# A change to a kernel

A Trainium2 kernel in raw Bass. Each change is traced through the code before it is run; then its result is given, and at the end why.

## The inputs

From the reference program:

~~~python
D_MODEL = 1024
BATCH = 1
SEQ = 256
DEPTH = 1
GLA_HEADS = 4
GLA_DK = 64
GLA_DV = 128
GLA_GATE_RANK = 16
GLA_GATE_TEMP = 16.0
GLA_CHUNK = 64
SWA_HEADS = 8
SWA_KV_HEADS = 2
SWA_HEAD_DIM = 64
SWA_WINDOW = 128
SWA_BLOCK = 128
PEER_HEADS = 8
PEER_N_KEYS = 128
PEER_N_EXPERTS = PEER_N_KEYS * PEER_N_KEYS
PEER_QUERY_DIM = 256
PEER_TOPK = 16
PEER_TOKEN_BLOCK = 128
RMS_EPS = 1e-6
GLA_QK_WIDTH = GLA_HEADS * GLA_DK
GLA_WIDTH = GLA_HEADS * GLA_DV
SWA_WIDTH = SWA_HEADS * SWA_HEAD_DIM
SWA_KV_WIDTH = SWA_KV_HEADS * SWA_HEAD_DIM
MIX_WIDTH = GLA_WIDTH + SWA_WIDTH
IN_WIDTH = 2 * GLA_QK_WIDTH + GLA_WIDTH + GLA_GATE_RANK + GLA_WIDTH + SWA_WIDTH + 2 * SWA_KV_WIDTH
DEPTH_2 = 2
N_HEADS = 8
HEAD_DIM = D_MODEL // N_HEADS
Q_LORA = 256
KV_LORA = 128
IDX_HEADS = 8
IDX_DIM = 64
IDX_TOPK_MAX = 256
N_KV_GROUPS = 2
HEADS_PER_GROUP = N_HEADS // N_KV_GROUPS
CMP_LEN = 32
CMP_STRIDE = 16
CMP_HID = 256
SLC_BLK = 64
N_SLC_MAX = 16
WIN = 512
D_FF = 4 * D_MODEL
Q_BLK = 128
def setup_inputs(seed=0):
    out = dict(first_inputs(seed))
    for name, value in second_inputs(seed + 1).items():
        if name != "x":
            out[name + "_2"] = value
    return out
def setup_inputs(seed=0):
    import zlib
    import numpy as np
    out = dict(_drawn_inputs(seed))
    spreads = {}
    factors = {'norm2_g': 3.291,
     'b_gla_alpha': 2.944,
     'gla_norm_g': 3.818,
     'swa_norm_g': 3.269,
     'g_attn_2': 2.708,
     'g_mlp_2': 15.709,
     'a_g_q_lat_2': 3.11,
     'a_g_kv_lat_2': 8.0,
     'a_g_k_idx_2': 3.164,
     'g_kv_shared_2': 200.0,
     'cmp_pos_k_2': 28.37,
     'g_final_2': 175.449,
     'cmp_pos_v_2': 64.0}
    for name, (base, spread) in spreads.items():
        noise = np.random.default_rng([zlib.crc32(name.encode()), seed]).standard_normal(out[name].shape)
        drawn = base * np.exp(spread * noise) if base else spread * noise
        out[name] = __import__('jax').numpy.asarray(drawn.astype(out[name].dtype))
    for name, factor in factors.items():
        out[name] = (out[name] * factor).astype(out[name].dtype)
    return out
~~~

## The kernel

This version passes the check below. Parts that the changes do not touch are left out, as marked.

~~~python
from contextlib import ExitStack
import concourse.bass as bass
from concourse import mybir
ALU = mybir.AluOpType
ACT = mybir.ActivationFunctionType
F32 = mybir.dt.float32
BF16 = mybir.dt.bfloat16
F32R = mybir.dt.float32r
U32 = mybir.dt.uint32
I32 = mybir.dt.int32
AX = mybir.AxisListType.X
P = 128
T = 256
TT = T // P
D = 1024
C = D // P
# ... lines 17 to 19 left out
GH, GK, GV, CHUNK, SUB = 4, 64, 128, 64, 16
# ... lines 21 to 24 left out
SH, SD = 8, 64
PH, NKEY, TOPK = 8, 128, 16
NH, HD = 8, 128
IH, IDIM, ITOP = 8, 64, 64
QL = 256
NB = 32
CL, CS, NCMP = 32, 16, 15
HID = 256
FF = 4096
BROW = 384
# ... lines 35 to 42 left out
MOD = 6 * C
ARING = 4
# ... lines 45 to 65 left out
BODY = 8
_COLS = [("b_ada", 48), ("n1", 8), ("n2", 8), ("b_alpha", 2), ("gla_g", 4), ("swa_g", 4), ("fin", 8),
         ("attn", 16), ("mlp", 16), ("q_lat", 2), ("kv_lat", 1), ("k_idx", 1), ("kv_sh", 8), ("fin2", 8),
         ("pos_k", 32), ("pos_v", 32)]
COL, _n = {}, 0
for _name, _k in _COLS:
    COL[_name] = _n
    _n += _k
NCOL = _n
NORMS = ["n1", "gla", "swa", "n2", "fin", "attn0", "lat", "mlp0", "attn1", "mlp1", "fin2"]
NORM = {n: i + 1 for i, n in enumerate(NORMS)}
def attention_units():
    units = [("swa", tt, j + 4 * half, 0, True, True) for tt in range(TT) for j in range(4) for half in range(2)]
    units += [("dsa", tt, h, 0, True, True) for tt in range(TT) for h in range(NH)]
    units += [("nsa", tt, h, b, b == 0, b == 1) for tt in range(TT) for h in range(NH) for b in range(2)]
    return units
UNITS = attention_units()
SPAN = {k: (min(i for i, u in enumerate(UNITS) if u[0] == k), 1 + max(i for i, u in enumerate(UNITS) if u[0] == k))
        for k in ("swa", "dsa", "nsa")}
# ... lines 85 to 91 stand in the diff
peer_read split_hi split_lo split_lo_pool x_hi x_split slice_hi slice_lo act_f32 act_hi gate_logits gates_exp lists_ready
lists_psum lists_copied ones_set onehots products combined weighted acc_done x_ready widx_psum
widx_copied rel_psum rel_relu rel_added causal_done relb_spread row_psum row_copied row_stored bias_loaded
bias_ready q_copied qabs_copied ckv_psum ckv_copied act_tiles hs_ready windows_ready hid_gelu hid_psum
hid_copied hid_spread kc_copied vc_ready gate_psum gate_exp cmp_psum cmp_shifted cmp_exp cmp_ready cmp_t
cmp_t_copied out_ready out_stored""".split()
def build(nc, xT_d, c_d, cols_d, ada_d, weights_d, small_d, alpha_d, keys_d, relb_d, onehot_d, sinks_d, out_d):
    ctx = ExitStack()
    with ctx:
# ... lines 101 to 112 left out
        s = {n: ctx.enter_context(nc.semaphore(n)) for n in SEMS}
        slot_full = [ctx.enter_context(nc.semaphore(f"slot_full{k}")) for k in range(RING)]
        ada_full = [ctx.enter_context(nc.semaphore(f"ada_full{k}")) for k in range(ARING)]
        ring = sb("ring", [P, RING, D])
        ring_lo = sb("ring_lo", [P, RING, D], F32R, where["ring"])
        ring_hi = sb("ring_hi", [P, 2, D], F32R)
        big = sb("big", [P, NKEY, T])
        XT = sb("XT", [P, C, T])
        Xh, Xl = sb("Xh", [P, C, T], F32R), sb("Xl", [P, C, T], F32R)
        scr = sb("scr", [P, 2 * D])
        sq = sb("sq", [P, C, T])
        R = sb("R", [P, 3 * T])
# ... lines 125 to 129 left out
        cols = sb("cols", [P, NCOL])
        mod = sb("mod", [P, 48])
        gain = sb("gain", [P, 2 * C])
        eps = sb("eps", [P, 1])
        stats = sb("stats", [P, 16])
        sinks = sb("sinks", [P, SH])
# ... lines 136 to 158 left out
        HTf = area("front", C, T)
        keysT = area("front", 2 * P)
        brow = area("front", NH, BROW)
        early = brow.rearrange("p a b -> p (a b)")
        Rg, Psw = early[:, 0:D], early[:, D:D + 4 * 288].rearrange("p (a b) -> p a b", b=288)
        aring = area("front", ARING, D)
        cs = area("front", D)
        walr = area("front", C, 16)
        walpha = area("front", 256)
# ... lines 168 to 189 left out
        relb = area("front", 8)
        oneh = area("front", BROW)
        relb_all = area("front", NH, P)
# ... lines 193 to 196 left out
        qi, qa = area("back", 4, T), area("back", NH, T)
# ... lines 198 to 202 left out
        KV = area("back", 12, T)
# ... lines 204 to 207 left out
        hx = area("back", 2, NH, 16)
        kc = area("back", 2 * NCMP)
        vcz = area("back", NH, P)
        gates = area("back", TT, 24)
        cmask, cbias = area("back", TT, 16), area("back", TT, 16)
        blk = area("back", NH)
        cS, cP = area("back", TT * NH, 16), area("back", TT * NH, 16)
        cst = area("back", 4, TT * NH)
# ... lines 216 to 220 left out
        pacc = ctx.enter_context(nc.psum_tensor("pacc", [P, C, T], F32))
        paccf = pacc[:, :, :].rearrange("p a b -> p (a b)")
        pu = ctx.enter_context(nc.psum_tensor("pu", [P, 2, 512], F32))
        pm = ctx.enter_context(nc.psum_tensor("pm", [P, 512], F32))
        pn = ctx.enter_context(nc.psum_tensor("pn", [P, 512], F32))
        iota_ps = paccf[:, 3 * 512:3 * 512 + P]
        row_dram = nc.dram_tensor("bias_row", (NH, P, BROW), F32, kind="Internal").ap()
        def slot(n):
            return ring[:, n % RING, :]
        def column(name, i=0):
            return cols[:, COL[name] + i:COL[name] + i + 1]
        def strided(view, dims):
            a = view.ap
            return bass.AP(tensor=view.tensor, offset=view.offset, ap=[list(a[0])] + [list(d) for d in dims])
        def spread(keys):
            a = keys.ap
# ... lines 237 to 242 stand in the diff
            return (paccf[:, 0:T], paccf[:, 1024:1024 + T])[k % 2] if k < GATED_FROM + GROUPS else (pm, pn)[k % 2][:, 0:T]
        def turned_psum(u):
            return paccf[:, (512, 1536)[u % 2]:(512, 1536)[u % 2] + T]
        def out_psum(w, rows):
            return paccf[rows, (1024, 0)[w % 2]:(1024, 0)[w % 2] + P]
# ... lines 248 to 251 left out
        halves = (slice(0, 512), slice(512, D))
        def split_high(act, name, k, g=None):
            n = SLOT[name] + k
            act.wait_ge(slot_full[n % RING], tick(g, BODY // RING * 16, 16 * (n // RING + 1)))
            act.wait_ge(s["slots_used"], tick(g, BODY, n - 1))
            for half in halves:
                nc.scalar.activation(ring_hi[:, n % 2, half], ring[:, n % RING, half], ACT.Copy).then_inc(s["split_hi"], 1)
        def split_low(eng, api, name, k, g=None):
            n = SLOT[name] + k
            for j, half in enumerate(halves):
                eng.wait_ge(s["split_hi"], tick(g, 2 * BODY, 2 * (SPLIT[name] + k) + j + 1))
                api.tensor_tensor(ring_lo[:, n % RING, half], ring[:, n % RING, half],
                                  ring_hi[:, n % 2, half], ALU.subtract).then_inc(s[LOW[name][0]], 1)
# ... lines 265 to 271 stand in the diff
                    sp.wait_ge(s["slots_used"], g * RING + (k + 1 - RING))
                    sp.dma_start(ring[:, k, :], weights_d[bass.ds(g * RING + k, 1), :, :].rearrange("a p n -> (a p) n"))\
                        .then_inc(slot_full[k], 16)
            sp.wait_ge(s["out_ready"], 1)
            sp.dma_start(out_d, sq[:, :, :].rearrange("p a b -> p (a b)")).then_inc(s["out_stored"], 16)
            sp.wait_ge(s["out_stored"], 16)
        @block.gpsimd
        def _(pool):
            n = [0]
            def step(ins):
                n[0] += 1
                ins.then_inc(s["chain_pool"], 1)
# ... lines 284 to 289 stand in the diff
                                         pattern=[[-1, P]], channel_multiplier=1))
            for half in range(2):
                m = mask64[half * 64:half * 64 + 64, :]
                step(nc.gpsimd.affine_select(out=m, in_=m, compare_op=ALU.is_ge, fill=0.0, base=0, pattern=[[1, CHUNK]],
                                             channel_multiplier=-1))
            step(nc.gpsimd.iota(iota_p, pattern=[[1, P]], base=0, channel_multiplier=0))
            step(nc.gpsimd.iota(iota_i, pattern=[[1, T]], base=-P, channel_multiplier=-1))
            step(nc.gpsimd.tensor_copy(iota[:, :], iota_p))
            step(nc.gpsimd.tensor_copy(ndist, iota_i))
            step(nc.gpsimd.affine_select(out=ndist, in_=ndist, compare_op=ALU.is_ge, fill=NEG, base=P,
# ... lines 300 to 306 stand in the diff
                        .then_inc(ada_full[k], 16)
            pool.wait_ge(s["x_split"], 2 * XSPLIT["w_out"] + 2)
            nc.gpsimd.memset(big[:, GATED_FROM:NKEY, :], 1.0).then_inc(s["ones_set"], 1)
            pool.wait_ge(s["slots_used"], SLOT["peer_q"])
            for i in range(2 * PH):
                split_low(pool, nc.gpsimd, "peer_q", i)
            with pool.Fori(0, NKEY // BODY) as g:
# ... lines 314 to 316 left out
            pool.wait_ge(s["row_stored"], 16)
            for h in range(NH):
                src = bass.AP(tensor=row_dram.tensor, offset=h * P * BROW + P - 1, ap=[[BROW - 1, P], [1, T]])
                pool.dma_start(Bt[:, h, :], src).then_inc(s["bias_loaded"], 16)
            pool.dma_start(small, small_d[:, :, 16:48]).then_inc(s["bias_loaded"], 16)
# ... lines 322 to 325 left out
            step(nc.gpsimd.affine_select(out=blk, in_=blk, compare_op=ALU.is_ge, fill=0.0, base=0,
                                         pattern=[[-16, NH]], channel_multiplier=1))
            step(nc.gpsimd.affine_select(out=blk, in_=blk, compare_op=ALU.is_ge, fill=0.0, base=15,
                                         pattern=[[16, NH]], channel_multiplier=-1))
            pool.wait_ge(s["bias_loaded"], 16 * (NH + 1))
            nc.gpsimd.affine_select(out=Bt, in_=Bt, compare_op=ALU.is_ge, fill=NEG, base=P,
                                    pattern=[[0, NH], [-1, T]], channel_multiplier=1).then_inc(s["bias_ready"], 1)
            pool.wait_ge(s["bias_ready"], 1)
            for tt in range(TT):
                n_key = (tt + 1) * P
                pool.wait_ge(s["rel_added"], NH * (tt + 1))
# ... lines 337 to 342 left out
        def _(pe):
            mm = nc.tensor.matmul
            def wait_slot(n):
                pe.wait_ge(slot_full[n % RING], 16 * (n // RING + 1))
            def project(n, e, rhs):
                wait_slot(n)
                if e >= 2:
                    pe.wait_ge(s["evacs"], e - 1)
# ... lines 351 to 353 left out
                last.then_inc(s["slots_used"], 1)
            def project_tokens(n, e, lhs):
                wait_slot(n)
                pe.wait_ge(s["evacs"], e - 1)
# ... lines 358 to 361 left out
                last.then_inc(s["slots_used"], 1)
            def norm_sum(k, chunks=C):
                pe.wait_ge(s["squares"], k)
                for c in range(chunks):
                    last = mm(pn[:, 0:T], ones[:, :], sq[:, c, :], start=(c == 0), stop=(c == chunks - 1))
                last.then_inc(s["sums"], 1)
            def split_ready(name, k, half, g):
                sem, before = LOW[name]
                pe.wait_ge(s[sem], tick(g, 2 * BODY, 2 * (before + k) + half + 1))
# ... lines 371 to 374 left out
            def up_slot(name, k, e, g, per_round, x=None):
                n = SLOT[name] + k
                pe.wait_ge(s["evacs"], tick(g, per_round, e - 1))
# ... lines 378 to 383 left out
                last.then_inc(s["slots_used"], 1)
            def down_slot(name, k, xh, xl, g):
# ... lines 386 to 390 left out
                last.then_inc(s["slots_used"], 1)
            def attend(kind, query, keys, values, extra=None):
                u0, u1 = SPAN[kind]
                def scores(u):
                    if u >= 4:
                        pe.wait_ge(s["att_biased"], u - 3)
                    mm(score_psum(u)[:, 0:keys_of(u)], query(u), keys(u), start=True, stop=True)\
# ... lines 398 to 407 left out
                def products(u):
# ... lines 409 to 418 left out
                    for k, (v, p) in enumerate(pairs):
                        last = mm(out, v, p, start=(k == 0 and UNITS[u][4]), stop=(k == len(pairs) - 1 and UNITS[u][5]))
                    last.then_inc(s["att_pv"], 1)
                for step in range(u0, u1 + 3):
                    if step < u1:
                        scores(step)
                    if u0 <= step - 2 < u1:
# ... lines 426 to 442 stand in the diff
                project(SLOT["w_in"] + i, USE["w_in"] + i, HTf)
                if i == 0:
                    pe.wait_ge(s["alr_copied"], 1)
                    for hp in range(HP):
                        last = mm(pn[:, hp * T:(hp + 1) * T], walpha[0:16, hp * P:(hp + 1) * P], alr[0:16, :],
                                  start=True, stop=True)
                    last.then_inc(s["z_psum"], 1)
            for i in range(13, 18):
                project_tokens(SLOT["w_in"] + i, USE["w_in"] + i, HTf)
            pe.wait_ge(s["gla_ops"], 1)
            pe.wait_ge(s["consts_made"], 1)
            def keys_at(h):
                return slice((h % 2) * 64, (h % 2) * 64 + 64)
            for h in range(GH):
                for c in range(NCHUNK):
                    for i in range(NSUB):
# ... lines 459 to 461 left out
                        last = mm((pm, pn)[h % 2][rows, col:col + SUB],
# ... lines 463 to 465 left out
            for hp in range(HP):
                for tt in range(TT):
                    last = nc.tensor.transpose(paccf[:, 512 + (hp * TT + tt) * P:512 + (hp * TT + tt + 1) * P],
# ... lines 469 to 471 left out
            for c in range(3):
                for h in range(GH):
                    rows = slice((c % 2) * 64, (c % 2) * 64 + 64)
                    base = 1024 + (c % 2) * 512 + (c // 2) * 256 + (h // 2) * GV
                    last = mm(paccf[keys_at(h), base:base + GV], klT[rows, h // 2, c // 2, keys_at(h)],
# ... lines 477 to 479 left out
            for h in range(GH):
                for c in range(NCHUNK):
                    rows = slice((c % 2) * 64, (c % 2) * 64 + 64)
                    base = (h * 2 + c // 2) * CHUNK
                    last = mm((pm, pn)[c % 2][:, base:base + CHUNK], vg[rows, c // 2, h, :],
# ... lines 485 to 496 left out
            mm(pn[:, :], ones[:, :], sq[:, 2:4, :], start=True, stop=True).then_inc(s["sums"], 1)
            pe.wait_ge(s["roots"], NORM["gla"])
# ... lines 499 to 510 left out
            pe.wait_ge(s["normed"], NORM["swa"])
# ... lines 512 to 514 left out
            pe.wait_ge(s["normed"], NORM["n2"])
            def key_scores(i):
                pe.wait_ge(s["evacs"], USE["peer_q"] + i + 1)
# ... lines 518 to 571 left out
            pe.wait_ge(s["normed"], NORM["attn0"])
            for i in range(4):
                project(SLOT["a_in"] + i, USE["a_in"] + i, HTb)
            pe.wait_ge(s["bias_loaded"], 16 * (NH + 1))
# ... lines 576 to 584 left out
            mm(pm[:, :], ones[:, :], sq[:, 2:4, :], start=True, stop=True).then_inc(s["sums"], 1)
            pe.wait_ge(s["normed"], NORM["lat"])
            for i in range(2):
# ... lines 588 to 593 left out
                last.then_inc(s["slots_used"], 1)
            n, e = SLOT["q_idx"], USE["q_idx"]
            wait_slot(n)
            pe.wait_ge(s["evacs"], e)
# ... lines 598 to 601 left out
            last.then_inc(s["slots_used"], 1)
# ... lines 603 to 610 left out
            last.then_inc(s["slots_used"], 1)
            pe.wait_ge(s["evacs"], e + 2)
# ... lines 613 to 629 left out
            last.then_inc(s["slots_used"], 1)
            for i in range(C):
                up_slot("a_o", i, USE["a_o"] + i, None, 0, "a_o" if i == 0 else None)
            def mlp(name):
                norm_sum(NORM[name])
                pe.wait_ge(s["normed"], NORM[name])
# ... lines 636 to 653 left out
            for kv in range(2):
                for i in range(8):
# ... lines 656 to 660 left out
                    last.then_inc(s["slots_used"], 1)
# ... lines 662 to 677 left out
            last.then_inc(s["slots_used"], 1)
# ... lines 679 to 686 left out
            pe.wait_ge(s["evacs"], USE["b_o"])
# ... lines 688 to 713 left out
        def _(act):
            n = [0]
            def step(ins):
                n[0] += 1
                ins.then_inc(s["chain_act"], 1)
                act.wait_ge(s["chain_act"], n[0])
            def f(out, in_, func, **k):
                return nc.scalar.activation(out, in_, func, **k)
            def squares(src, dst):
                f(dst, src, ACT.Square).then_inc(s["squares"], 1)
            def root(k, width=D):
                act.wait_ge(s["sums"], k)
                f(R[:, 0:T], pn[:, 0:T], ACT.Sqrt, scale=1.0 / width, bias=eps[:, 0:1]).then_inc(s["roots"], 1)
            def x_high(x, j):
                f(Xh[:, 4 * j:4 * j + 4, :], x, ACT.Copy).then_inc(s["x_hi"], 1)
# ... lines 729 to 731 left out
            def evac(n_slot, dst, src, **k):
                act.wait_ge(s["slots_used"], n_slot + 1)
                f(dst, src, k.pop("func", ACT.Copy), **k).then_inc(s["evacs"], 1)
            def attend(kind, out_of):
                u0, u1 = SPAN[kind]
                Sx, Px, PTx = (Ssw, Psw, PTsw) if kind == "swa" else (Sb, Pb, PTb)
                def exps(u):
# ... lines 739 to 742 left out
                    f(Px[:, u % 4, 0:wid], Sx[:, u % 4, 0:wid], ACT.Exp, bias=stats[:, u % 4:u % 4 + 1],
                      accum_out=stats[:, 4 + u % 4:5 + u % 4]).then_inc(s["att_exp"], 1)
                def copies(u):
# ... lines 746 to 748 left out
                    f(PTx[:, u % 2, 0:keys_of(u)], turned_psum(u)[:, 0:keys_of(u)],
                      ACT.Copy).then_inc(s["att_copied"], 1)
                def outs(u):
                    if UNITS[u][5]:
                        rows, dst = out_of(u)
                        w = OUTNO[u]
                        act.wait_ge(s["att_pv"], u + 1)
                        f(dst, out_psum(w, rows), ACT.Copy)\
                            .then_inc(s["att_out"], 1)
                for st in range(u0, u1 + 4):
                    if st < u1:
                        exps(st)
                    if u0 <= st - 2 < u1:
# ... lines 762 to 787 stand in the diff
            for i in range(18):
                e = USE["w_in"] + i
                src = entry(e)
                n_slot = SLOT["w_in"] + i
                if i < 2:
                    evac(n_slot, qg[:, i, :], src, scale=float(GK) ** -0.5)
                elif i < 4:
                    evac(n_slot, kg[:, i - 2, :], src)
                elif i < 8:
                    evac(n_slot, rs[:, i - 4, :], src, func=ACT.Silu)
                elif i < 12:
                    evac(n_slot, qs[:, i - 8, :], src, scale=float(SD) ** -0.5)
                elif i == 12:
                    evac(n_slot, ks, src)
                elif i < 17:
                    evac(n_slot, vg[:, :, i - 13, :], src.rearrange("p (a b) -> p a b", a=TT))
                else:
                    evac(n_slot, vs, src.rearrange("p (a b) -> p a b", a=TT))
            act.wait_ge(s["ex_ready"], 1)
            inv = 1.0 / GATE_TEMP
            f(zb, B, ACT.Exp, scale=inv)
            f(eqp, eqp, ACT.Exp, scale=inv)
            f(ebl, ebl, ACT.Exp, scale=inv)
            f(eb, strided(B[:, 0, CHUNK - 1:CHUNK], [[CHUNK, HP * NCHUNK]]), ACT.Exp, scale=inv)
            f(kp, kp, ACT.Exp, scale=inv).then_inc(s["ex_done"], 1)
            act.wait_ge(s["kl_psum"], 1)
            f(klT, paccf[:, 512:1024].rearrange("p (a b c) -> p a b c", a=HP, b=TT), ACT.Copy).then_inc(s["kl_copied"], 1)
            act.wait_ge(s["intra_psum"], 1)
            for par in range(2):
                dst = og.rearrange("p h (a b t) -> p h a b t", a=2, b=2)[:, :, :, par, :]
                last = f(dst, (pm, pn)[par][:, :].rearrange("p (h a t) -> p h a t", h=GH, a=2), ACT.Copy)
# ... lines 819 to 822 left out
            act.wait_ge(s["row_stored"], 16)
            f(Rg[:, 0:512], pm[:, :], ACT.Sqrt, scale=1.0 / GV, bias=eps[:, 0:1])
            f(Rg[:, 512:1024], pn[:, :], ACT.Sqrt, scale=1.0 / GV, bias=eps[:, 0:1]).then_inc(s["roots"], 1)
# ... lines 826 to 836 left out
            act.wait_ge(s["normed"], NORM["swa"])
# ... lines 838 to 845 left out
            act.wait_ge(s["normed"], NORM["n2"])
# ... lines 847 to 863 left out
            act.wait_ge(s["row_stored"], 16)
            def expert_tile(k, g=None):
                act.wait_ge(s["slots_used"], tick(g, BODY, SLOT["peer_u"] + k + 1))
                dst = big[:, k, :] if g is None else big[:, bass.ds(g * BODY + k, 1), :]
                f(dst, entry(USE["peer_u"] + k), ACT.Gelu).then_inc(s["evacs"], 1)
            def gated_tile(k, place, g=None):
                act.wait_ge(s["slots_used"], tick(g, BODY, SLOT["peer_u"] + k + 1))
                act.wait_ge(s["weighted"], tick(g, BODY, k - GATED_FROM + 1))
                f(place, entry(USE["peer_u"] + k), ACT.Gelu).then_inc(s["evacs"], 1)
            def value_slice(k, g=None):
                src = big[:, k, :] if g is None else big[:, bass.ds(g * BODY + k, 1), :]
                f(vh[:, k % 2, :], src, ACT.Copy).then_inc(s["slice_hi"], 1)
# ... lines 876 to 917 left out
            act.wait_ge(s["evacs"], USE["a_in"] + 4)
# ... lines 919 to 922 left out
            f(wi, pm[:, 0:TT * IH].rearrange("p (a b) -> p a b", a=TT), ACT.Copy,
              scale=float(IH) ** -0.5 * float(IDIM) ** -0.5).then_inc(s["widx_copied"], 1)
            act.wait_ge(s["sums"], NORM["lat"])
            f(R[:, 0:T], pn[:, 0:T], ACT.Sqrt, scale=1.0 / QL, bias=eps[:, 0:1])
            f(R[:, T:3 * T], pm[:, :], ACT.Sqrt, scale=1.0 / P, bias=eps[:, 0:1]).then_inc(s["roots"], 1)
            for i in range(2):
                act.wait_ge(s["slots_used"], SLOT["uq"] + i + 1)
                last = f(qT[:, 4 * i:4 * i + 4, :], pacc[:, 4 * i:4 * i + 4, :], ACT.Copy)
            last.then_inc(s["q_copied"], 1)
            act.wait_ge(s["slots_used"], SLOT["q_idx"] + 1)
            for j in range(2):
                f(qi[:, 2 * j:2 * j + 2, :], pu[:, (USE["q_idx"] + j) % 2, :].rearrange("p (a b) -> p a b", a=2), ACT.Copy)\
                    .then_inc(s["evacs"], 1)
            act.wait_ge(s["ckv_psum"], 1)
            f(ckvT, pn[:, 0:T].rearrange("p (a b) -> p a b", a=TT), ACT.Copy).then_inc(s["ckv_copied"], 1)
            act.wait_ge(s["slots_used"], SLOT["uk"] + 1)
            f(qa, pacc[:, :, :], ACT.Copy, scale=float(HD) ** -0.5).then_inc(s["qabs_copied"], 1)
# ... lines 940 to 947 left out
            act.wait_ge(s["slots_used"], SLOT["uv"] + 1)
# ... lines 949 to 951 left out
            def mlp(name, x_no, tiles):
# ... lines 953 to 955 left out
                act.wait_ge(s["normed"], NORM[name])
                both_high(HTb)
                def hidden_tile(k, g=None):
                    j, done = k % 4, (k // BODY) * 4 + k % 4
                    act.wait_ge(s["slots_used"], tick(g, BODY, SLOT[name] + k + 1))
                    f(relu_t[:, j, :], entry(USE[name] + j), ACT.Relu).then_inc(s["evacs"], 1)
                    act.wait_ge(s["evacs"], tick(g, 4, USE[name] + done + 1))
                    f(act_t[:, j, :], relu_t[:, j, :], ACT.Square).then_inc(s["act_f32"], 1)
                    act.wait_ge(s["act_f32"], tick(g, 4, tiles + done + 1))
                    f(act_h[:, j, :], act_t[:, j, :], ACT.Copy).then_inc(s["act_hi"], 1)
# ... lines 966 to 989 left out
            act.wait_ge(s["normed"], NORM["attn1"])
            both_high(HTb)
            for kv in range(2):
                act.wait_ge(s["slots_used"], SLOT[("w1k", "w1v")[kv]] + 8)
                f(hgelu[0:2 * NCMP, kv, :], (pm, pn)[kv][0:2 * NCMP, 0:HID], ACT.Gelu_apprx_tanh).then_inc(s["hid_gelu"], 1)
            act.wait_ge(s["hid_psum"], 1)
            f(hid.rearrange("p a b c -> p (a b) c"),
              paccf[:, 0:P].rearrange("p (a c) -> p a c", c=32)[:, :, 0:2 * NCMP], ACT.Copy).then_inc(s["hid_copied"], 1)
            act.wait_ge(s["slots_used"], SLOT["w2"] + 1)
            f(kc, pm[:, 64:64 + 2 * NCMP], ACT.Copy).then_inc(s["kc_copied"], 1)
# ... lines 1000 to 1006 left out
            f(gates, pm[:, 0:TT * 24].rearrange("p (a b) -> p a b", a=TT), ACT.Exp, scale=-1.0).then_inc(s["gate_exp"], 1)
# ... lines 1008 to 1010 left out
            f(pcT, pm[:, 0:T].rearrange("p (a b) -> p a b", a=TT), ACT.Copy).then_inc(s["cmp_t_copied"], 1)
# ... lines 1012 to 1023 left out
        def _(dve):
            v = nc.vector
            n = [0]
            def step(ins):
                n[0] += 1
                ins.then_inc(s["chain_dve"], 1)
                dve.wait_ge(s["chain_dve"], n[0])
# ... lines 1031 to 1037 left out
            def scaled(dst, src, gains, k, width=T):
                dve.wait_ge(s["roots"], k)
                step(v.reciprocal(R[:, 0:T], R[:, 0:T]))
                for c in range(len(gains)):
                    last = v.scalar_tensor_tensor(dst[:, c, :], src[:, c, :], gains[c], R[:, 0:T], ALU.mult, ALU.mult)
                return last
            def attend(kind, bias, gate=None, filler=None):
                u0, u1 = SPAN[kind]
                Sx, Px = (Ssw, Psw) if kind == "swa" else (Sb, Pb)
                def logits(u):
# ... lines 1048 to 1051 left out
                    bias(u, Sx[:, u % 4, 0:L], score_psum(u)[:, 0:L])
                    dve.wait_ge(s["att_biased"], u + 1)
                    wid = L + (1 if kind == "swa" else 0)
                    v.reduce_max(stats[:, u % 4:u % 4 + 1], Sx[:, u % 4, 0:wid], AX, negate=True)\
                        .then_inc(s["att_max"], 1)
                def normed(u):
                    dve.wait_ge(s["att_exp"], u + 1)
                    step(v.reciprocal(stats[:, 8 + u % 4:9 + u % 4], stats[:, 4 + u % 4:5 + u % 4]))
                    L = keys_of(u)
                    pr = Px[:, u % 4, 0:L]
                    if gate is None:
                        last = v.tensor_scalar(pr, pr, stats[:, 8 + u % 4:9 + u % 4], None, ALU.mult)
                    else:
                        last = v.tensor_scalar(pr, pr, stats[:, 8 + u % 4:9 + u % 4], gate(u), ALU.mult, ALU.mult)
                    last.then_inc(s["att_normed"], 1)
                for st in range(u0, u1 + 1):
                    if st < u1:
                        logits(st)
                    if u0 <= st - 1:
                        normed(st - 1)
                    if filler is not None:
                        filler(st - u0)
            v.memset(ones[:, :], 1.0)
            v.memset(zeros[:, :], 0.0)
# ... lines 1076 to 1098 stand in the diff
                last = v.tensor_tensor_scan(B[:, hp, :], scanmask, la[:, hp, :], 0.0, ALU.mult, ALU.add)
            step(last)
            NS = HP * T // SUB
            Bf = B.rearrange("p a b -> p (a b)")
            mid = strided(Bf[:, SUB // 2:SUB // 2 + 1], [[SUB, NS], [0, SUB]])
            v.tensor_tensor(eqp.rearrange("p a b -> p (a b)").rearrange("p (a b) -> p a b", b=SUB),
                            Bf.rearrange("p (a b) -> p a b", b=SUB), mid, ALU.subtract)
            by_chunk = Bf.rearrange("p (a b) -> p a b", b=CHUNK)
            lastb = strided(Bf[:, CHUNK - 1:CHUNK], [[CHUNK, HP * NCHUNK], [0, CHUNK]])
            v.tensor_tensor(ebl.rearrange("p a b -> p (a b)").rearrange("p (a b) -> p a b", b=CHUNK),
                            lastb, by_chunk, ALU.subtract)
            for i in range(NSUB):
                o = i * SUB + SUB // 2
                ref = strided(Bf[:, o:o + 1], [[CHUNK, HP * NCHUNK], [0, CHUNK]])
                last = v.tensor_tensor(kp[:, i, :].rearrange("p (a b) -> p a b", b=CHUNK), ref, by_chunk, ALU.subtract)
            step(last)
            v.tensor_scalar(kp, kp, 80.0 * GATE_TEMP, None, ALU.min).then_inc(s["ex_ready"], 1)
            modulation(2 * C, 18)
            dve.wait_ge(s["ex_done"], 1)
            dve.wait_ge(s["evacs"], 18)
            v.tensor_tensor(qe, qg, zb, ALU.mult)
            v.tensor_tensor(qp, qg, eqp, ALU.mult)
            v.tensor_tensor(kl, kg, ebl, ALU.mult)
            kgf = kg.rearrange("p a b -> p (a b)")
            for i in range(NSUB):
                last = v.tensor_tensor(kp[:, i, :], kp[:, i, :], kgf, ALU.mult)
            last.then_inc(s["gla_ops"], 1)
            modulation(2 * C + 18, 6)
            dve.wait_ge(s["gla_scores"], 1)
            dve.wait_ge(s["consts_made"], 1)
            for par in range(2):
                dst = pm_sb.rearrange("p (a b) c d -> p a b c d", b=2)[:, :, par, :, :]
                m = strided(mask64, [[0, 2], [0, TT], [1, CHUNK]])
                last = v.tensor_tensor(dst, (pm, pn)[par][:, 0:T].rearrange("p (a c d) -> p a c d", a=2, c=TT), m,
                                       ALU.mult)
            last.then_inc(s["gla_scores_masked"], 1)
            dve.wait_ge(s["state_psum"], 1)
            def added(c):
                base = 1024 + (c % 2) * 512 + (c // 2) * 256
                return paccf[:, base:base + 256].rearrange("p (a b) -> p a b", a=HP)
# ... lines 1139 to 1149 left out
            for par in range(2):
                src = paccf[:, 512 + par * 512:1024 + par * 512].rearrange("p (a t) -> p a t", a=2)[:, :, CHUNK:T]
                dst = ogh[:, :, par, CHUNK:T]
                last = v.tensor_tensor(dst, src, dst, ALU.add)
            last.then_inc(s["gla_o_ready"], 1)
            dve.wait_ge(s["roots"], NORM["gla"])
# ... lines 1156 to 1159 left out
            last.then_inc(s["normed"], 1)
            dve.wait_ge(s["normed"], NORM["gla"])
            v.tensor_tensor(og, og, rs, ALU.mult).then_inc(s["gla_done"], 1)
# ... lines 1163 to 1172 left out
            dve.wait_ge(s["ada_used"], MOD)
            step(v.tensor_tensor(mod[:, 16:48], mod[:, 16:48], cols[:, COL["b_ada"] + 16:COL["b_ada"] + 48], ALU.add))
# ... lines 1175 to 1177 left out
            v.tensor_copy(stats[:, 0:1], stats[:, 0:1]).then_inc(s["normed"], 1)
            x_low("w_out", os_, 1)
            def residual(name, gate=None):
                for i in range(C):
# ... lines 1182 to 1184 left out
                    dve.wait_ge(s["slots_used"], SLOT[name] + i + 1)
                    if gate is None:
                        v.tensor_tensor(XT[:, i, :], entry(e), XT[:, i, :], ALU.add).then_inc(s["evacs"], 1)
                    else:
                        v.scalar_tensor_tensor(XT[:, i, :], entry(e), gate(i), XT[:, i, :], ALU.mult, ALU.add)\
                            .then_inc(s["evacs"], 1)
                dve.wait_ge(s["evacs"], USE[name] + C)
                v.tensor_copy(stats[:, 0:1], stats[:, 0:1]).then_inc(s["x_ready"], 1)
# ... lines 1193 to 1196 left out
            last.then_inc(s["normed"], 1)
# ... lines 1198 to 1253 left out
            v.tensor_tensor(g3, g3, strided(mx[:, 0:1], [[1, 16], [0, 16]]), ALU.subtract).then_inc(s["gate_logits"], 1)
# ... lines 1255 to 1257 left out
            v.tensor_tensor(lists[:, 2, :, :].rearrange("p a (h k) -> p (a h) k", k=16), g3,
                            strided(mx[:, 0:1], [[1, 16], [0, 16]]), ALU.mult).then_inc(s["lists_ready"], 1)
# ... lines 1260 to 1278 left out
            def weigh(k, place, g=None):
                dve.wait_ge(s["evacs"], tick(g, BODY, USE["peer_u"] + k + 1))
                w = big[:, k, :] if g is None else big[:, bass.ds(g * BODY + k, 1), :].rearrange("p a b -> p (a b)")
                v.tensor_tensor(w, place, w, ALU.mult).then_inc(s["weighted"], 1)
            def slice_low(k, g=None):
                dve.wait_ge(s["slice_hi"], tick(g, BODY, k + 1))
                src = big[:, k, :] if g is None else big[:, bass.ds(g * BODY + k, 1), :].rearrange("p a b -> p (a b)")
                v.tensor_tensor(vl[:, k % 2, :], src, vh[:, k % 2, :], ALU.subtract).then_inc(s["slice_lo"], 1)
            v.tensor_copy(stats[:, 0:1], stats[:, 0:1]).then_inc(s["combined"], 2)
            v.tensor_copy(stats[:, 1:2], stats[:, 1:2]).then_inc(s["weighted"], 2)
# ... lines 1289 to 1327 left out
            scaled(XT, XT, [column("fin", c) for c in range(C)], NORM["fin"]).then_inc(s["x_ready"], 1)
            dve.wait_ge(s["x_ready"], 3)
            v.tensor_copy(stats[:, 0:1], stats[:, 0:1]).then_inc(s["normed"], 1)
            scaled(HTb, XT, [column("attn", c) for c in range(C)], NORM["attn0"]).then_inc(s["normed"], 1)
            dve.wait_ge(s["roots"], NORM["lat"])
# ... lines 1333 to 1336 left out
            v.scalar_tensor_tensor(ki, ki, column("k_idx"), R[:, 2 * T:3 * T], ALU.mult, ALU.mult)\
                .then_inc(s["normed"], 1)
            dve.wait_ge(s["widx_copied"], 1)
            for i in range(TT * IH):
# ... lines 1341 to 1343 left out
                if i % IH:
                    dve.wait_ge(s["rel_added"], i)
                    v.scalar_tensor_tensor(score[:, tt, 0:L], rel[:, i % 4, 0:L], wi[:, tt, h:h + 1], score[:, tt, 0:L],
                                           ALU.mult, ALU.add).then_inc(s["rel_added"], 1)
# ... lines 1348 to 1351 left out
            for r in range(ITOP // 8):
                for tt in range(TT):
                    L = (tt + 1) * P
                    src = score if r == 0 else work
                    last = v.max(top8[:, tt, :], src[:, tt, 0:L])
                step(last)
                for tt in range(TT):
                    L = (tt + 1) * P
                    src = score if r == 0 else work
# ... lines 1361 to 1367 left out
            def dsa_bias(u, S, ps):
# ... lines 1369 to 1371 left out
                v.tensor_tensor(S, S, selb[:, tt, 0:L], ALU.add).then_inc(s["att_biased"], 1)
# ... lines 1373 to 1377 left out
            def mlp_out(name, k):
                scaled(HTb, XT, [column("mlp", (0 if name == "mlp0" else C) + c) for c in range(C)], NORM[name])\
                    .then_inc(s["normed"], 1)
# ... lines 1381 to 1400 left out
                v.tensor_tensor(XT[:, :, :], pacc[:, :, :], XT[:, :, :], ALU.add).then_inc(s["x_ready"], 1)
# ... lines 1402 to 1404 left out
            v.tensor_copy(stats[:, 0:1], stats[:, 0:1]).then_inc(s["hs_ready"], 1)
# ... lines 1406 to 1410 left out
            last.then_inc(s["normed"], 1)
# ... lines 1412 to 1414 left out
            dve.wait_ge(s["evacs"], USE["kv"] + 4)
            for kv in range(2):
                for g in range(2):
                    src = strided(KV[:, 2 * kv + g, 0:1], [[1, CL], [CS, NCMP]])
# ... lines 1419 to 1424 left out
            for j in range(2):
                for g in range(2):
                    src = strided(hid[:, 1, j, g * NCMP:g * NCMP + 1], [[0, 4], [1, NCMP]])
# ... lines 1428 to 1431 left out
            dve.wait_ge(s["slots_used"], SLOT["w2"] + 1)
# ... lines 1433 to 1463 left out
            def nsa_bias(u, S, ps):
                L = keys_of(u)
                v.tensor_tensor(S, ps, Bt[:, UNITS[u][2], T - L:T], ALU.add).then_inc(s["att_biased"], 1)
# ... lines 1467 to 1473 left out
            scaled(sq, XT, [column("fin2", c) for c in range(C)], NORM["fin2"]).then_inc(s["out_ready"], 1)
def kernel(**inputs):
# ... lines 1476 to 1479 left out
    def tiles(w):
        return w.reshape(C, P, -1, P).transpose(2, 1, 0, 3).reshape(-1, P, D)
# ... lines 1482 to 1485 left out
    qs = qs.reshape(D, SH, SD)[:, pair].reshape(D, -1)
    w_out = a["w_out"][0]
    w_out = np.concatenate([w_out[:512], w_out[512:].reshape(SH, SD, D)[pair].reshape(512, D)])
    swa_g = a["swa_norm_g"][0].reshape(SH, SD)[pair].reshape(-1)
    u = a["peer_u"][0].reshape(NKEY, NKEY, C, P).transpose(1, 3, 2, 0).reshape(NKEY, P, D)
    v = a["peer_v"][0].reshape(NKEY, NKEY, D).transpose(1, 0, 2)
# ... lines 1492 to 1494 left out
    def rows2(w):
        return w.reshape(2, P, -1, 512).transpose(2, 1, 0, 3).reshape(-1, P, D)
    def mlp(l):
        up = tiles(a["w_up_2"][l]).reshape(-1, 4, P, D)
        down = a["w_down_2"][l].reshape(-1, 4, P, D)
        return np.concatenate([up, down], axis=1).reshape(-1, P, D)
    def w1(w):
        return w.reshape(8, 4, P, HID).transpose(0, 2, 1, 3).reshape(8, P, D)
    w2 = np.concatenate([w.reshape(2, P, P).transpose(1, 0, 2).reshape(P, 256)
                         for w in (a["cmp_w2_k_2"], a["cmp_w2_v_2"])] + [np.zeros((P, 512), np.float32)], axis=1)[None]
    b_in = a["b_w_in_2"][0]
    weights = np.concatenate([
        tiles(np.concatenate([qg, kg, rg, qs, ks, vg, vs], axis=1)), tiles(w_out),
        tiles(a["w_peer_q"][0]), u, v, a_tiles, rows2(a["a_w_uq_2"][0].reshape(QL, -1)),
        rows2(a["a_w_q_idx_2"][0].reshape(QL, -1)), a["a_w_uk_2"][0].transpose(2, 1, 0).reshape(1, P, D),
        a["a_w_uv_2"][0].reshape(1, P, D), tiles(a["a_w_o_2"][0]), mlp(0), tiles(a["w_kv_shared_2"])[list(KV_TILES)],
        w1(a["cmp_w1_k_2"]), w1(a["cmp_w1_v_2"]), w2, tiles(b_in[:, :D]), tiles(a["b_w_o_2"][0]), mlp(1)])
    assert weights.shape == (NSLOT, P, D)
# ... lines 1513 to 1521 stand in the diff
        a["cmp_pos_k_2"].T, a["cmp_pos_v_2"].T], axis=1)
    dist = np.maximum(255 - np.arange(BROW), 0)
    exact = NB // 2
    ratio = np.log(np.maximum(dist, 1).astype(np.float32) / np.float32(exact)) / np.float32(np.log(4096 / exact))
    large = exact + (ratio * np.float32(NB - exact)).astype(np.int32)
    bucket = np.where(dist < exact, dist, np.minimum(large, NB - 1))
# ... lines 1528 to 1534 stand in the diff
    }
    arrays = {"in_" + k: np.ascontiguousarray(x) for k, x in arrays.items()}
    nc = bacc.Bacc("TRN2", target_bir_lowering=False, num_devices=1)
    args = [nc.dram_tensor(k, x.shape, mybir.dt.from_np(x.dtype), kind="ExternalInput").ap() for k, x in arrays.items()]
    args.append(nc.dram_tensor("outT", (P, C * T), F32, kind="ExternalOutput").ap())
    build(nc, *args)
    r = run_bass_kernel_spmd(nc, [arrays], core_ids=[0])
    return r.results[0]["outT"].reshape(P, C, T).transpose(2, 1, 0).reshape(1, T, D)
~~~

## The check

Each version is built for the chip and then run in the instruction-level simulator with its race detector on. The run must end, and the outputs must be finite and agree with the reference within bounds. A version can fail by a data race, a semaphore race, a deadlock, NaN or inf, wrong values, a read of memory that it has not written, or a refusal by the build. The simulator fills memory that was never written with NaN and refuses most reads of bytes that still belong to an earlier tile.

## Change 1, to the kernel above

~~~diff
--- before.py
+++ after.py
@@ -85,7 +85,7 @@
 OUTNO = []
 for _u in UNITS:
     OUTNO.append((OUTNO[-1] if OUTNO else -1) + (1 if _u[4] else 0))
-SEMS = """inputs_loaded consts_made casts_made c_silu ada_used chain_dve chain_act chain_pool slots_used evacs alr_psum
+SEMS = """c_loaded x_loaded cols_loaded small_loaded xn_ready h_scaled h_chunks consts_made casts_made c_silu ada_used chain_dve chain_act chain_pool slots_used evacs alr_psum
 alr_copied z_psum squares sums roots normed la_parts ex_ready ex_done gla_ops kl_psum kl_copied gla_scores
 gla_scores_masked state_psum states_ready intra_psum inter_psum intra_copied gla_o_ready gla_done att_scored
 att_biased att_max att_exp att_normed att_transposed att_copied att_pv att_out peer_scored peer_copied
@@ -237,6 +237,8 @@
             return bass.AP(tensor=keys.tensor, offset=keys.offset, ap=[list(a[0]), [1, 4], [0, P]])
         def score_psum(u):
             return (pm[:, 0:T], pn[:, 0:T], pu[:, 0, 0:T], pu[:, 1, 0:T])[u % 4]
+        def row_bank(h):
+            return paccf[:, h % 2 * 512:(h % 2 + 1) * 512]
         def entry(e):
             return pu[:, e % 2, 0:T]
         def slab_psum(k):
@@ -265,7 +267,14 @@
         block = ctx.enter_context(nc.Block())
         @block.sync
         def _(sp):
+            for dst, src, sem in ((cols[:, :], cols_d, "cols_loaded"), (relb[0:NB, :], relb_d, "small_loaded"),
+                                  (oneh[0:NB, :], onehot_d, "small_loaded"), (walr, small_d[:, :, 0:16], "small_loaded"),
+                                  (walpha[0:16, :], alpha_d, "small_loaded"), (keysT, keys_d, "small_loaded"),
+                                  (sinks[:, :], sinks_d.partition_broadcast(P), "small_loaded")):
+                sp.dma_start(dst, src).then_inc(s[sem], 16)
             for k in range(RING):
+                if k < 2:
+                    sp.wait_ge(s["ada_used"], 2 * C - 4 + 2 * k)
                 sp.dma_start(ring[:, k, :], weights_d[k, :, :]).then_inc(slot_full[k], 16)
             with sp.Fori(1, NSLOT // RING) as g:
                 for k in range(RING):
@@ -284,6 +293,11 @@
                 pool.wait_ge(s["chain_pool"], n[0])
             for k in range(ARING):
                 pool.dma_start(aring[:, k, :], ada_d[k, :, :]).then_inc(ada_full[k], 16)
+            with pool.Fori(1, 2 * C // ARING) as g:
+                for k in range(ARING):
+                    pool.wait_ge(s["ada_used"], g * ARING + (k + 1 - ARING))
+                    pool.dma_start(aring[:, k, :], ada_d[bass.ds(g * ARING + k, 1), :, :].rearrange("a p n -> (a p) n"))\
+                        .then_inc(ada_full[k], 16)
             step(nc.gpsimd.memset(ident[:, :], 0.0))
             step(nc.gpsimd.memset(mask64, 1.0))
             step(nc.gpsimd.affine_select(out=ident[:, :], in_=ident[:, :], compare_op=ALU.not_equal, fill=1.0, base=0,
@@ -300,7 +314,7 @@
                                          pattern=[[-1, T]], channel_multiplier=1))
             nc.gpsimd.affine_select(out=ndist, in_=ndist, compare_op=ALU.is_ge, fill=NEG, base=-1,
                                     pattern=[[1, T]], channel_multiplier=-1).then_inc(s["consts_made"], 1)
-            with pool.Fori(1, MOD // ARING) as g:
+            with pool.Fori(2 * C // ARING, MOD // ARING) as g:
                 for k in range(ARING):
                     pool.wait_ge(s["ada_used"], g * ARING + (k + 1 - ARING))
                     pool.dma_start(aring[:, k, :], ada_d[bass.ds(g * ARING + k, 1), :, :].rearrange("a p n -> (a p) n"))\
@@ -426,17 +440,17 @@
                         transposes(step - 2)
                     if u0 <= step - 3 < u1:
                         products(step - 3)
-            pe.wait_ge(s["inputs_loaded"], 16 * 9)
+            pe.wait_ge(s["casts_made"], 1)
+            norm_sum(NORM["n1"])
+            pe.wait_ge(s["small_loaded"], 16 * 6)
             pe.wait_ge(s["relb_spread"], 1)
             for h in range(NH):
                 if h >= 2:
                     pe.wait_ge(s["row_copied"], h - 1)
-                mm((pm, pn)[h % 2][:, 0:BROW], relb_all[0:NB, h, :], oneh[0:NB, :], start=True, stop=True)\
+                mm(row_bank(h)[:, 0:BROW], relb_all[0:NB, h, :], oneh[0:NB, :], start=True, stop=True)\
                     .then_inc(s["row_psum"], 1)
-            pe.wait_ge(s["row_copied"], NH)
-            norm_sum(NORM["n1"])
-            pe.wait_ge(s["normed"], NORM["n1"])
             for c in range(C):
+                pe.wait_ge(s["h_chunks"], c + 1)
                 last = mm(pm[0:16, 0:T], walr[:, c, :], HTf[:, c, :], start=(c == 0), stop=(c == C - 1))
             last.then_inc(s["alr_psum"], 1)
             for i in range(13):
@@ -762,26 +776,30 @@
                         copies(st - 2)
                     if u0 <= st - 4 < u1:
                         outs(st - 4)
-            for dst, src in ((cs, c_d.partition_broadcast(P)), (XT[:, :, :], xT_d), (cols[:, :], cols_d), (walr, small_d[:, :, 0:16]),
-                             (walpha[0:16, :], alpha_d), (keysT, keys_d), (relb[0:NB, :], relb_d),
-                             (oneh[0:NB, :], onehot_d), (sinks[:, :], sinks_d.partition_broadcast(P))):
-                act.dma_start(dst, src).then_inc(s["inputs_loaded"], 16)
-            act.wait_ge(s["inputs_loaded"], 16 * 9)
+            act.dma_start(cs, c_d.partition_broadcast(P)).then_inc(s["c_loaded"], 16)
+            act.dma_start(XT[:, :, :], xT_d).then_inc(s["x_loaded"], 16)
             act.wait_ge(s["casts_made"], 1)
+            act.wait_ge(s["c_loaded"], 16)
             f(cs, cs, ACT.Silu).then_inc(s["c_silu"], 1)
+            act.wait_ge(s["x_loaded"], 16)
             squares(XT[:, :, :], sq[:, :, :])
+            root(NORM["n1"])
             for h in range(NH):
                 act.wait_ge(s["row_psum"], h + 1)
-                f(brow[:, h, :], (pm, pn)[h % 2][:, 0:BROW], ACT.Copy).then_inc(s["row_copied"], 1)
-            act.wait_ge(s["row_copied"], NH)
-            act.dma_start(row_dram.rearrange("h p n -> p h n"), brow).then_inc(s["row_stored"], 16)
-            root(NORM["n1"])
+                f(brow[:, h, :], row_bank(h)[:, 0:BROW], ACT.Copy).then_inc(s["row_copied"], 1)
+            act.wait_ge(s["xn_ready"], 1)
+            for c in range(C):
+                act.wait_ge(s["h_scaled"], c + 1)
+                f(HTf[:, c, :], HTf[:, c, :], ACT.Identity, bias=mod[:, 2 * c + 1:2 * c + 2],
+                  scale=mod[:, 2 * c:2 * c + 1]).then_inc(s["h_chunks"], 1)
             act.wait_ge(s["alr_psum"], 1)
             f(alr[0:16, :], pm[0:16, 0:T], ACT.Copy).then_inc(s["alr_copied"], 1)
             act.wait_ge(s["z_psum"], 1)
             for hp in range(HP):
                 last = f(zb[:, hp, :], pn[:, hp * T:(hp + 1) * T], ACT.Identity, bias=column("b_alpha", hp))
             step(last)
+            act.wait_ge(s["row_copied"], NH)
+            act.dma_start(row_dram.rearrange("h p n -> p h n"), brow).then_inc(s["row_stored"], 16)
             step(f(zab, zb, ACT.Abs))
             step(f(zab, zab, ACT.Exp, scale=-1.0))
             f(zln, zab, ACT.Ln, bias=ones[:, 0:1]).then_inc(s["la_parts"], 1)
@@ -1076,23 +1094,34 @@
             v.memset(scanmask, 1.0)
             step(v.memset(eps[:, :], EPS))
             v.memset(strided(scanmask[:, 0:1], [[CHUNK, NCHUNK]]), 0.0).then_inc(s["casts_made"], 1)
-            dve.wait_ge(s["inputs_loaded"], 16 * 9)
-            v.tensor_copy(relb_all[0:NB, :, :], strided(relb[0:NB, 0:1], [[1, NH], [0, P]])).then_inc(s["relb_spread"], 1)
             def modulation(first, count):
                 for n in range(first, first + count):
                     dve.wait_ge(ada_full[n % ARING], 16 * (n // ARING + 1))
                     v.tensor_tensor_reduce(out=aring[:, n % ARING, :], in0=aring[:, n % ARING, :], in1=cs, scale=1.0, scalar=0.0,
                                            op0=ALU.mult, op1=ALU.add, accum_out=mod[:, n:n + 1]).then_inc(s["ada_used"], 1)
+            dve.wait_ge(s["cols_loaded"], 16)
+            first = cols[:, COL["b_ada"]:COL["b_ada"] + 2 * C]
+            step(v.tensor_scalar(strided(first[:, 0:1], [[2, C]]), strided(first[:, 0:1], [[2, C]]), 1.0, None, ALU.add))
             dve.wait_ge(s["c_silu"], 1)
-            modulation(0, 2 * C)
-            dve.wait_ge(s["ada_used"], 2 * C)
-            step(v.tensor_tensor(mod[:, 0:16], mod[:, 0:16], cols[:, COL["b_ada"]:COL["b_ada"] + 16], ALU.add))
-            step(v.tensor_scalar(gain[:, 0:8], mod[:, 8:16], 1.0, None, ALU.add))
-            step(v.tensor_tensor(gain[:, 0:8], gain[:, 0:8], cols[:, COL["n1"]:COL["n1"] + 8], ALU.mult))
-            step(scaled(HTf, XT, [gain[:, c:c + 1] for c in range(C)], NORM["n1"]))
+            modulation(0, 6)
+            dve.wait_ge(s["small_loaded"], 16 * 6)
+            v.tensor_copy(relb_all[0:NB, :, :], strided(relb[0:NB, 0:1], [[1, NH], [0, P]])).then_inc(s["relb_spread"], 1)
+            dve.wait_ge(s["roots"], NORM["n1"])
+            step(v.reciprocal(R[:, 0:T], R[:, 0:T]))
             for c in range(C):
-                last = v.tensor_scalar(HTf[:, c, :], HTf[:, c, :], mod[:, c:c + 1], None, ALU.add)
-            last.then_inc(s["normed"], 1)
+                last = v.scalar_tensor_tensor(HTf[:, c, :], XT[:, c, :], column("n1", c), R[:, 0:T], ALU.mult, ALU.mult)
+            last.then_inc(s["xn_ready"], 1)
+            for c in range(3):
+                dve.wait_ge(s["ada_used"], 6)
+                v.tensor_tensor(mod[:, 2 * c:2 * c + 2], mod[:, 2 * c:2 * c + 2], first[:, 2 * c:2 * c + 2], ALU.add)\
+                    .then_inc(s["h_scaled"], 1)
+            for c in range(3, C):
+                modulation(2 * c, 2)
+                dve.wait_ge(s["ada_used"], 2 * c + 2)
+                v.tensor_tensor(mod[:, 2 * c:2 * c + 2], mod[:, 2 * c:2 * c + 2], first[:, 2 * c:2 * c + 2], ALU.add)\
+                    .then_inc(s["h_scaled"], 1)
+            dve.wait_ge(s["h_chunks"], C)
+            v.tensor_copy(stats[:, 0:1], stats[:, 0:1]).then_inc(s["normed"], 1)
             dve.wait_ge(s["la_parts"], 1)
             step(v.scalar_tensor_tensor(la, zb, 0.0, zln, ALU.min, ALU.subtract))
             for hp in range(HP):
@@ -1513,9 +1542,10 @@
     small = np.concatenate([alr, a_in[:, 448:456], b_in[:, D:]], axis=1).reshape(C, P, 48).transpose(1, 0, 2)
     def cols(x):
         return x.reshape(-1, P).T
+    by_chunk = [i for c in range(C) for i in (C + c, c)] + list(range(2 * C, MOD))
     k_idx_g = a["a_g_k_idx_2"][0]
     columns = np.concatenate([
-        cols(a["b_ada"][0]), cols(a["norm1_g"][0]), cols(a["norm2_g"][0]), cols(a["b_gla_alpha"][0]),
+        cols(a["b_ada"][0])[:, by_chunk], cols(a["norm1_g"][0]), cols(a["norm2_g"][0]), cols(a["b_gla_alpha"][0]),
         cols(a["gla_norm_g"][0]), cols(swa_g), cols(a["final_g"]), cols(a["g_attn_2"].reshape(-1)),
         cols(a["g_mlp_2"].reshape(-1)), cols(a["a_g_q_lat_2"][0]), cols(a["a_g_kv_lat_2"][0]),
         cols(np.concatenate([k_idx_g, k_idx_g])), cols(a["g_kv_shared_2"]), cols(a["g_final_2"]),
@@ -1528,7 +1558,7 @@
     onehot = (bucket[None, :] == np.arange(NB)[:, None]).astype(np.float32)
     arrays = {
         "xT": a["x"][0].reshape(T, C, P).transpose(2, 1, 0),
-        "c": a["c"][0], "cols": columns, "ada": a["w_ada"][0].T.reshape(MOD, P, D),
+        "c": a["c"][0], "cols": columns, "ada": a["w_ada"][0].T.reshape(MOD, P, D)[by_chunk],
         "weights": weights, "small": small, "w_alpha": a["w_gla_alpha"][0],
         "keys": np.concatenate([a["peer_keys_1"][0].T, a["peer_keys_2"][0].T], axis=1),
         "rel_bias": a["rel_bias_2"], "bucket_onehot": onehot, "sinks": a["swa_sinks"][0],
~~~

### Trace

1. The hunks in order.
 - `SEMS` drops `inputs_loaded` and gains `c_loaded`, `x_loaded`, `cols_loaded`, `small_loaded`, `xn_ready`, `h_scaled`, `h_chunks`.
 - `row_bank(h)` names PSUM columns 0:512 or 512:1024 of `paccf`.
 - SP issues seven input loads, and ring slots 0 and 1 wait on `ada_used`.
 - Pool moves ada rounds 1 to 3 ahead of its constants; the old loop starts at round 4.
 - PE does `norm_sum` first, then row products in `row_bank`, then alr products per chunk on `h_chunks`.
 - ACT issues two loads, takes the root early, writes `HTf` chunks with scale and bias, and stores `brow` later.
 - DVE adds 1 to even `b_ada` columns, splits the modulation, writes normalised `HTf`, and ends with a copy on `stats[:, 0:1]` for `normed`.
 - The host permutes `b_ada` and `ada` with `by_chunk`.

2. Load counts. `cols_loaded` gets one DMA and is awaited at 16. `small_loaded` gets relb, oneh, walr, walpha, keysT and sinks: six DMAs, awaited at 96. The shared semaphore is awaited only at its full total, so partial completions of different DMAs cannot satisfy it. `c_loaded` and `x_loaded` have one DMA each. All nine old loads are present.

3. Can SP hang on `sp.wait_ge(s["ada_used"], 2 * C - 4 + 2 * k)`? The values are 12 and 14. DVE reaches 6 in `modulation(0, 6)`, then 8, 10, 12, 14, 16 in c = 3..7. Nothing in that loop waits for ring data. The wait clears.

4. Pool rounds. At g=1, k=0 the wait is `ada_used` >= 1; g=2, k=1 gives 6; g=3, k=3 gives 12, before row 15 lands in slot 3. DVE waits 16*(15//4+1)=64 on `ada_full[3]`, exactly four loads. The later loop starts at g=4, k=0 with 13. Each reload follows use of row n-4. Constants start only after `ada_used` 12, but the early DVE and PE work does not wait for `consts_made`.

5. The start cycle. DVE memsets give `casts_made`. ACT performs Silu, giving `c_silu`, then squares after x lands. PE waits `casts_made` and squares, so `ones` and `sq` exist, and gives `sums`; ACT writes `R`, giving `roots` = 1. DVE meanwhile does six rows, waits 96 and gives `relb_spread`. PE then does eight row products. DVE passes `roots` and writes `HTf`. No edge returns to an unfinished predecessor.

6. PSUM banks. h=0 uses bank 0, h=1 bank 1, and h=2 waits `row_copied` >= 1; h=7 waits 6, covering h=5 in its bank. The ACT root reads pn, a different bank. The alr product writes pm, which has no earlier user now. z products write pn after `alr_copied`, which stands behind the root on ACT. Later bank 1 transposes by PE come after `h_chunks`, behind all eight row copies on ACT. The Trainium skill gives ScalarE as strict FIFO. No overlap appears.

7. Does the earlier `HTf` write hit row-product data? Storage offsets of `relb_all`, `oneh` and `HTf` depend on left-out lines of `area`; the printed lines do not decide it. `brow` could already overlap in time with the `HTf` write before, through the in-flight store. The store now waits `row_copied` 8, and `Rg` is written only after `row_stored` 16.

8. Values. `by_chunk` gives row 2c = scale C+c and row 2c+1 = shift c. `first` even columns get +1 under `step`. `mod[:, 2c:2c+2]` gains both, then `h_scaled` reaches c+1. ACT computes scale `mod[:, 2c]` times x plus bias `mod[:, 2c+1]`, which is (1+scale)·x·n1·R + shift, the old formula. For c=0, DVE waits 6 rows; for c=7, `modulation(14, 2)` and wait 16. Rows 16..47 keep their order. ACT waits `xn_ready` before overwriting in place; PE waits each `h_chunks`. `tensor_scalar`, `scalar_tensor_tensor` and Identity on SBUF are legal as used.

9. The tail: `dve.wait_ge(s["h_chunks"], C)` then `v.tensor_copy(stats[:, 0:1], stats[:, 0:1]).then_inc(s["normed"], 1)`. Who wrote `stats[:, 0:1]` before this? It is a fresh `sb("stats", [P, 16])`. DVE's start writes `ones`, `zeros`, `scanmask`, `eps`; then `first`, `aring`, `mod`, `relb_all`, `R`, `HTf`. None is `stats`. The DVE start prints contiguously from `v.memset(ones` through the hunk, so no memset hides there. Pool's printed start writes ident, mask64, iotas and ndist. ACT's start writes cs, sq, R, brow, HTf.

10. The first printed writer of column 0 is `reduce_max(stats[:, u % 4:...` in `attend`, for u=0 of swa, whose scores need q/k evacuations after `w_in`, much later. The older self-copies of `stats` for `normed` come after swa attention, when the column is filled; this new one comes before it. No DMA targets `stats`.

11. Consequence. The copy reads 128 never-written words, NaN-filled by the simulator. Its result would be overwritten before use and the output would stay sound, but the read itself is a listed failure and happens on every schedule. Removed `normed` increment: the count is still 1 here, so later norms keep their numbers.

12. Weighing: loads, bank reuse, ring timing and values close. The storage overlap in step 7 stays undecided and only possible. The certain fault is the self-copy of an unwritten `stats` column before attention, expected to stop the run as a read of unwritten memory; a report as NaN on the way is the next most likely label.

Verdict before the run: it reads memory that it has not written, or goes out of bounds (chance of passing: 6 in 100).

### Result

The version read memory that it had not written, or went out of bounds.

~~~text
RuntimeError: Attempt to read data for sbuf tensor stats_68 (id: 25) accessed memory that's uninitialized
~~~

## Trying a fix

Steps 9 to 11 found this fault. The message's tensor `stats_68` is `stats`, whose column 0 the new `normed` copy reads before attention. The instruction only has to carry the increment behind `h_chunks`, so a write without a source suffices; the later self-copies stand after attention.

~~~diff
--- before.py
+++ after.py
@@ -1122,5 +1122,5 @@
                     .then_inc(s["h_scaled"], 1)
             dve.wait_ge(s["h_chunks"], C)
-            v.tensor_copy(stats[:, 0:1], stats[:, 0:1]).then_inc(s["normed"], 1)
+            v.memset(stats[:, 0:1], 0.0).then_inc(s["normed"], 1)
             dve.wait_ge(s["la_parts"], 1)
             step(v.scalar_tensor_tensor(la, zb, 0.0, zln, ALU.min, ALU.subtract))
~~~

`memset` reads nothing, so the unwritten column is no longer touched as a source, and `normed` still reaches 1 after the eight chunks. Column 0 is rewritten by `reduce_max` on the same engine after further waits, and nothing uses the zero. The count is unchanged. The remaining risk is a second fault that the stop hid, such as an overlap of `HTf` with other `front` areas in left-out lines. Chance of passing: 84 in 100.

The patched version passed the check.

The run confirms that the unwritten read was the only fault that the check met; the patched version was not run on a chip. The patch cures it: `memset` has no source, and the wait and the increment stay as they were. It adds no order and gives up nothing of the change. Reading a column already written, such as `eps[:, 0:1]`, would have been another place to mend, untested.

## Why change 1 failed

The rule is the checker's: a version can fail by a read of memory that it has not written. The passing kernel gave the first `normed` increment from `last = v.tensor_scalar(HTf[:, c, :], ...)`, which the norm needed anyway, so no placeholder stood there. On a chip the copy would read leftover bytes and write its result to the same column, and `reduce_max` rewrites the column before its printed use, so by the printed code only the checker objects; not run on a chip.

The trace in hindsight. The trace's verdict and the forecast of the fix were right. Steps 9 and 10 decided it, by asking who wrote `stats[:, 0:1]` before the copy. Step 7 is right that the old store of `brow` could be in flight during the `HTf` write: ACT issued the store before `root(NORM["n1"])`, and DVE wrote `HTf` after `roots` with no wait on `row_stored`. That is an overlap in time only; whether `brow` and `HTf` share bytes rests on left-out offsets. Step 7's doubt about `relb_all`, `oneh` and `HTf` rests on left-out `area` lines too; the pass of the patched version, which keeps those lines, settles it for the simulator only. Step 9's list of what the ACT start writes leaves out writes such as the `XT` load, `alr` and `zb`, harmlessly, since none of them is `stats`. The recounts in steps 2 to 4 hold: 96, 12, 14, 64 and 13.

To carry over. When an instruction is added or moved only to carry a semaphore increment, check that every operand it reads has already been written at that point.
